# A change to a kernel

A Trainium2 kernel in raw Bass. Each change is traced through the code before it is run; then its result is given, and at the end why.

## The inputs

From the reference program:

~~~python
D_MODEL = 1024
BATCH = 1
SEQ = 1024
DEPTH = 1
D_MIX = D_MODEL
ATTN_HEADS = 8
ATTN_KV_HEADS = 2
ATTN_HEAD_DIM = 64
ATTN_GROUP = ATTN_HEADS // ATTN_KV_HEADS
WINDOW = 128
BLOCK = 128
N_BUCKETS = 32
MAX_DISTANCE = 128
GDN_HEADS = 4
GDN_HEAD_DIM = 128
CONV_K = 5
CHUNK = 64
N_DIR = 2
D_FF = 4 * D_MODEL
EPS = 1e-6
ATTN_Q = ATTN_HEADS * ATTN_HEAD_DIM
ATTN_KV = ATTN_KV_HEADS * ATTN_HEAD_DIM
GDN_W = GDN_HEADS * GDN_HEAD_DIM
D_IN = ATTN_Q + 2 * ATTN_KV + 4 * GDN_W + 2 * N_DIR * GDN_HEADS
SPLIT_POINTS = (ATTN_Q,
                ATTN_Q + ATTN_KV,
                ATTN_Q + 2 * ATTN_KV,
                ATTN_Q + 2 * ATTN_KV + 3 * GDN_W,
                ATTN_Q + 2 * ATTN_KV + 4 * GDN_W,
                ATTN_Q + 2 * ATTN_KV + 4 * GDN_W + N_DIR * GDN_HEADS)
FOX_HEADS = 8
FOX_HEAD_DIM = 64
FOX_WIDTH = FOX_HEADS * FOX_HEAD_DIM
DIFF_HEADS = 4
DIFF_QK_DIM = 64
DIFF_V_DIM = 2 * DIFF_QK_DIM
DIFF_WIDTH = DIFF_HEADS * DIFF_V_DIM
N_BRANCHES = 2
def setup_inputs(seed=0):
    out = dict(first_inputs(seed))
    for name, value in second_inputs(seed + 1).items():
        if name != "x":
            out[name + "_2"] = value
    return out
def setup_inputs(seed=0):
    import zlib
    import numpy as np
    out = dict(_drawn_inputs(seed))
    spreads = {}
    factors = {'norm_mix_w': 3.206,
     'attn_sink': 64.0,
     'gdn_norm_w': 5.08,
     'norm_ffn_w': 7.595,
     'lambda_q1_2': 64.0,
     'lambda_k1_2': 5.27,
     'lambda_q2_2': 36.08,
     'lambda_k2_2': 27.096}
    for name, (base, spread) in spreads.items():
        noise = np.random.default_rng([zlib.crc32(name.encode()), seed]).standard_normal(out[name].shape)
        drawn = base * np.exp(spread * noise) if base else spread * noise
        out[name] = __import__('jax').numpy.asarray(drawn.astype(out[name].dtype))
    for name, factor in factors.items():
        out[name] = (out[name] * factor).astype(out[name].dtype)
    return out
~~~

## The kernel

This version passes the check below. Parts that the changes do not touch are left out, as marked.

~~~python
import math
from contextlib import ExitStack
import numpy as np
import concourse.bass as bass
from concourse import mybir
ACT = mybir.ActivationFunctionType
ALU = mybir.AluOpType
F32 = mybir.dt.float32
F32R = mybir.dt.float32r
BF16 = mybir.dt.bfloat16
AX_X = mybir.AxisListType.X
P = 128
S, D = 1024, 1024
NT = S // P
KT = D // P
H8, HD = 8, 64
GH, GD = 4, 128
CONV = 5
# ... lines 19 to 25 left out
(N_ATT, N_CONV, N_Z, N_AB, N_OUT1, N_FFN, N_FOX, N_FGT, N_ZA, N_GA, N_QB, N_VB, N_ZB, N_GB, N_BR, N_OUT2, N_END) = (
    0, 6, 18, 22, 23, 31, 95, 107, 108, 112, 122, 130, 134, 138, 144, 152, 160)
# ... lines 28 to 32 left out
C_SEL = C_SIN + S
C_OH = C_SEL + H8 * P
C_ALL = C_OH + 512
V_MIX, V_FFN, V_FIN, V_PRE, V_POST, V_GDN, V_SUB, V_CONV = 0, 8, 16, 24, 32, 40, 41, 42
V_ROWS = V_CONV + 12 * CONV
# ... lines 38 to 73 left out
def build(nc, a, out):
    ctx = ExitStack()
    with ctx:
        used = []
        def sb(name, shape, dt, at):
            size = int(np.prod(shape[1:])) * (2 if dt == BF16 else 4)
            assert at * 1024 + size <= 212832, name
            used.append(name)
            return nc.alloc_sbuf_tensor_at(name, list(shape), dt, offset=16512 + int(at * 1024))
        spent = []
        def sem(name):
            return ctx.enter_context(nc.semaphore(name))
        def mixer_sem(name):
            spent.append(sem(name))
            return spent[-1]
# ... lines 89 to 91 left out
        def dram(name, shape):
            return nc.dram_tensor(name, list(shape), F32, kind="Internal").ap()
        hT = sb("hT", [P, KT, S], F32, 0)
        XAh, XAl = sb("XAh", [P, 4, S], F32R, 32), sb("XAl", [P, 4, S], F32R, 48)
        XBh, XBl = sb("XBh", [P, 4, S], F32R, 64), sb("XBl", [P, 4, S], F32R, 80)
        def xh(k):
            return (XAh if k < 4 else XBh)[:, k % 4]
        def xl(k):
            return (XAl if k < 4 else XBl)[:, k % 4]
        Wraw = sb("Wraw", [P, 2, KT, P], F32, 96)
        Wh, Wl = sb("Wh", [P, 2, KT, P], F32R, 104), sb("Wl", [P, 2, KT, P], F32R, 112)
        K0 = 120
        ident = sb("ident", [P, P], F32, K0)
        ones = sb("ones", [P, P], F32, K0 + 0.5)
        tri = sb("tri", [P, 4, P], F32, K0 + 1)
        pv = sb("pv", [P, V_ROWS], F32, K0 + 3)
        eps = sb("eps", [P, 2], F32, K0 + 3.5)
        negm = sb("negm", [P, 64], F32, K0 + 3.75)
        sums = sb("sums", [P, 64], F32, K0 + 4)
        rden = sb("rden", [P, 64], F32, K0 + 4.25)
        diagb = sb("diagb", [P, P], BF16, K0 + 4.5)
        identb = sb("identb", [P, P], BF16, K0 + 4.75)
        rows = sb("rows", [P, 32], F32, K0 + 5)
        lam = sb("lam", [P, 8], F32, K0 + 5.25)
        abT = sb("abT", [P, NT, 16], F32, K0 + 5.5)
# ... lines 117 to 120 left out
        small = sb("small", [P, 2, 64], F32, K0 + 7)
        R = 128
# ... lines 123 to 128 left out
        PS = ctx.enter_context(nc.psum_tensor("PS", [P, 8, 512], F32))
        def pair(s):
            return PS[:, 2 * s:2 * s + 2, :].rearrange("p b n -> p (b n)")
        w_in = [sem("w_in0"), sem("w_in1")]
        slot_open = sem("slot_open")
        w_ready = sem("w_ready")
        mm_done = sem("mm_done")
        ps_free = sem("ps_free")
# ... lines 137 to 141 left out
        def pairs(eng, n0, count, body):
            with eng.Fori(0, count // 2) as i:
                for s in range(2):
                    body(i * 2 + (n0 + s), i * 2 + s, (n0 + s) % 2)
        def each(n0, count, body):
            for j in range(count):
                body(n0 + j, j, (n0 + j) % 2)
# ... lines 149 to 153 left out
        def cols(w, c0, width=P):
            return w.rearrange("(k p) f -> p k f", p=P)[:, :, c0:c0 + width]
        def load_group(sp, n0, count, w, c0, loop=True):
# ... lines 157 to 200 left out
        def product(pe, n, slot, xs, x_ready=None):
# ... lines 202 to 212 left out
        model = [(k, xh(k), xl(k)) for k in range(KT)]
        half_done, half_free = sem("half_done"), sem("half_free")
# ... lines 215 to 230 left out
        def fill_quota(step, part, steps, tiles):
            at = [(2 * step + part + i) * 48 * tiles // (2 * steps) for i in range(2)]
            return at[1] - at[0]
        def fill_halves(step, steps, tiles):
            lo, hi = step * 48 * tiles // steps, (step + 1) * 48 * tiles // steps
            return range(lo // 24, hi // 24)
# ... lines 237 to 250 left out
        sq_done, sq_used, acc_done, ms_done, root_done, xn_done, xh_done, x_ready = [
            sem(x) for x in ("sq_done", "sq_used", "acc_done", "ms_done", "root_done", "xn_done", "xh_done", "x_ready")]
        def norm_act(act, r, split_out):
            for k in range(KT):
                if 8 * r + k >= 2:
                    act.wait_ge(sq_used, 8 * r + k - 1)
                act.activation(sq[:, k % 2], hT[:, k], ACT.Square).then_inc(sq_done, 1)
            act.wait_ge(ms_done, r + 1)
            act.activation(rstd[:], pair(3), ACT.Sqrt, scale=1.0 / D, bias=eps[:, 0:1]).then_inc(root_done, 1)
            if split_out is not None:
                for k in range(KT):
                    act.wait_ge(xn_done, 8 * split_out + k + 1)
                    act.activation(xh(k), xn[:, k % 2], ACT.Copy).then_inc(xh_done, 1)
        def norm_pe(pe, r):
            pe.wait_ge(acc_done, r + 1)
            for b in range(2):
                mm = pe.matmul(PS[:, 6 + b, :], ones[:], acc[:, b * 512:(b + 1) * 512], start=True, stop=True)
            mm.then_inc(ms_done, 1)
# ... lines 269 to 299 left out
        spill, x_back, store_in = sem("spill"), sem("x_back"), sem("store_in")
        x_scr = dram("x_scr", [P, KT, S])
        z_scr = dram("z_scr", [4, P, S])
        gate_scr = dram("gate_scr", [16, P, S])
        line_scr = dram("line_scr", [P, H8, 512])
# ... lines 305 to 322 left out
        def pe_phase0(pe):
# ... lines 324 to 326 left out
            for g in range(2 * KT):
                k, half, bank = g // 2, g % 2, g % 4
# ... lines 329 to 336 left out
        def act_phase0(act):
            for g in range(0, 2 * KT, 2):
                act.wait_ge(xT_done, g + 1)
                act.activation(hT[:, g // 2, 0:512], PS[:, g % 4], ACT.Copy).then_inc(xT_act, 1)
        def dve_phase0(dve):
# ... lines 342 to 345 left out
            dve.tensor_copy(pv[:], PS[:, 7, 0:V_ROWS])
            for g in range(1, 2 * KT, 2):
                dve.wait_ge(xT_done, g + 1)
                dve.tensor_copy(hT[:, g // 2, 512:1024], PS[:, g % 4]).then_inc(xT_dve, 1)
# ... lines 350 to 372 stand in the diff
                    pool.wait_ge(mm_done, j - 1)
                pool.tensor_copy(Wh[:, j % 2], Wraw[:, j % 2])
# ... lines 375 to 380 stand in the diff
            pool.wait_ge(mm_done, N_AB - 1)
            pool.tensor_copy(Wh[:, s, :, 0:16], Wraw[:, s, :, 0:16])
            pool.drain()
# ... lines 384 to 486 stand in the diff
                pe.wait_ge(w_exp, u + 1)
# ... lines 488 to 608 stand in the diff
        eg = sb("eg", [P, 5, 64], F32, 27)
        gate = sb("gate", [P, NT, 8], F32, 28.25)
        beta = sb("beta", [P, NT, 8], F32, 28.5)
# ... lines 612 to 618 stand in the diff
            "turned", "squared", "summed", "root", "khat", "v_copied", "khat_turned", "kT_copied")]
        def sp_phase3(sp):
            load_group(sp, N_OUT1, 2, a["w_out"], 0, loop=False)
# ... lines 622 to 627 stand in the diff
            return x.unsqueeze(2).to_broadcast([P, x.shape[-1], n])
        def heads(x):
            return x.rearrange("p (h c) -> p h c", c=GD)
        def pe_phase3(pe):
# ... lines 632 to 656 left out
        def act_phase3(act):
# ... lines 658 to 870 left out
        def dve_phase4(dve):
            for p in range(NP2):
# ... lines 873 to 902 left out
                for e in range(2):
# ... lines 904 to 907 left out
                    for d in range(2):
                        dve.wait_ge(d_s[d], s + 1)
                        dve.wait_ge(d_sd[d], s + 1)
                        dve.tensor_tensor(St[d][:], St[d][:], heads(bank(d, 2)), ALU.add).then_inc(d_st[d], 1)
                    dve.drain()
                    for d in range(2):
                        dve.wait_ge(d_o2[d], s + 1)
                        dve.tensor_tensor(t1[e][d][:], t1[e][d][:], heads(bank(d, 3)), ALU.add).then_inc(d_t1[d], 1)
        zT = sb("zT", [P, 4, S], F32, R)
        on = sb("on", [P, 2, 512], F32, 23)
        yg = sb("yg", [P, 2, 512], F32, R + 64)
        msq = sb("msq", [P, 2, 512], F32, R + 68)
        p_on, p_sq, p_ss, p_root, p_n, p_t, p_y, p_hi, p_lo = [mixer_sem("post_" + x) for x in (
            "scaled", "squared", "summed", "root", "normed", "turned", "gated", "hi", "lo")]
        def sp_phase5(sp):
# ... lines 923 to 928 stand in the diff
                act.activation(msq[:, t % 2], on[:, t % 2], ACT.Square).then_inc(p_sq, 1)
                act.wait_ge(p_ss, t + 1)
                act.activation(ss[:, 4 * t:4 * t + 4], ss[:, 4 * t:4 * t + 4], ACT.Sqrt, scale=1.0 / GD, bias=eps[:, 0:1]
                               ).then_inc(p_root, 1)
                act.wait_ge(p_y, t + 1)
                act.activation(XBh[:, :, t * P:(t + 1) * P], heads(yg[:, t % 2]), ACT.Copy).then_inc(p_hi, 1)
        def pe_phase5(pe):
# ... lines 936 to 940 left out
        def dve_phase5(dve):
            dve.wait_ge(z_back, 16)
            def scale(t):
# ... lines 944 to 964 left out
        def sp_phase6(sp):
# ... lines 966 to 1093 left out
        def dve_phase10(dve):
# ... lines 1095 to 1101 left out
            dve.drain()
            dve.tensor_tensor(lf[:, 1], lf[:, 0], lf[:, 1], ALU.subtract)
            dve.drain()
            dve.tensor_tensor_scan(cum[:], lf[:, 2], lf[:, 1], 0.0, ALU.mult, ALU.add)
        aS = sb("aS", [P, 2, S], F32, R + 56)
        gbuf = sb("gbuf", [P, 2, S], F32, R + 64)
# ... lines 1108 to 1112 left out
        gate_out = [late_sem("gate_out0"), late_sem("gate_out1")]
# ... lines 1114 to 1116 left out
        first_piece = [0]
        for u in range(UF):
# ... lines 1119 to 1130 stand in the diff
            def spread(h, half, p):
                if p:
                    pe.wait_ge(f_pt, p)
                if half or h:
                    pe.wait_ge(f_cbc, 2 * h + half)
                pe.matmul(PS[:, 6], sel[:, h * P:(h + 1) * P], cum[:, half * 512:(half + 1) * 512],
                          start=True, stop=True).then_inc(f_cb, 1)
            def scores(u):
# ... lines 1139 to 1148 left out
            def turn(u, c, w, spreads):
# ... lines 1150 to 1159 left out
            def values(u, c, w):
# ... lines 1161 to 1190 left out
        def act_phase11(act):
            def spread_copy(h, half):
# ... lines 1193 to 1195 left out
                act.activation(cB[:, h % 2, half * 512:(half + 1) * 512], PS[:, 6], ACT.Copy).then_inc(f_cbc, 1)
            def exps(u):
                w = (u % NT + 1) * P
                act.wait_ge(f_red, u + 1)
                act.activation(aS[:, u % 2, 0:w], aS[:, u % 2, 0:w], ACT.Exp, bias=negm[:, u:u + 1], scale=-1.0,
                               accum_out=sums[:, u:u + 1]).then_inc(f_exp, 1)
# ... lines 1202 to 1204 left out
            for u in range(UF):
                h, i = divmod(u, NT)
                for c, w in pieces(i):
                    p = first_piece[u] + c
                    if c == 0 and i in (5, 6) and h < H8 - 1:
                        spread_copy(h + 1, i - 5)
# ... lines 1211 to 1217 stand in the diff
            def maxes(u):
                h, i = divmod(u, NT)
                w = (i + 1) * P
                dve.wait_ge(f_s, u + 1)
                if i == 0:
                    dve.wait_ge(f_cbc, 2 * h + 2)
                if u >= 2:
                    dve.wait_ge(f_t, first_piece[u - 1])
                dve.tensor_tensor_reduce(aS[:, u % 2, 0:w], pair(1 + u % 2)[:, 0:w], cB[:, h % 2, 0:w], 1.0, BIG,
                                         ALU.add, ALU.min, negm[:, u:u + 1]).then_inc(f_red, 1)
            def copies(u, c, w):
                p = first_piece[u] + c
                dve.wait_ge(f_t, p + 1)
                if p >= 2:
                    dve.wait_ge(f_pv, p - 1)
                dve.tensor_copy(aPT[:, p % 2, 0:w * P], PS[:, 6, 0:w * P]).then_inc(f_pt, 1)
            def norm(h):
                us = slice(h * NT, h * NT + NT)
                dve.wait_ge(f_exp, h * NT + NT)
                dve.reciprocal(rden[:, us], sums[:, us])
                dve.drain()
                dve.wait_ge(f_pv, first_piece[h * NT + NT])
                dve.tensor_tensor(otok[:, :, h * HD:(h + 1) * HD], PS[:, 7].rearrange("p (i c) -> p i c", c=HD),
                                  bc(rden[:, us], HD), ALU.mult).then_inc(f_norm, 1)
# ... lines 1242 to 1312 left out
        def dve_phase12(dve):
# ... lines 1314 to 1318 left out
            for g in range(8):
                dst = (Qb if g < 4 else Kb)[:, g % 4]
# ... lines 1321 to 1338 left out
        def dve_phase13(dve):
# ... lines 1340 to 1344 left out
            dve.drain()
            dve.sem_inc(lam_dot, 1)
            dve.wait_ge(lam_exp, 1)
            dve.tensor_tensor(lam[:, 4:5], lam[:, 3:4], lam[:, 2:3], ALU.subtract)
            dve.drain()
# ... lines 1350 to 1357 left out
        DIFF_FILL = list(range(N_ZB, N_BR))
        def sp_phase14(sp):
            load_range(sp, N_ZB + 2, N_BR + 2)
# ... lines 1361 to 1367 stand in the diff
            def scores(u):
                h, i = divmod(u, NT)
                for m in range(2):
                    r = slice(HD * m, HD * m + HD)
# ... lines 1372 to 1378 left out
            def turn(u, c, w):
                p = first_piece[u] + c
                if c == 0:
                    pe.wait_ge(b_pd, u + 1)
                if p >= 1:
                    pe.wait_ge(b_pt, p)
                for b in range(w):
                    k = 4 * c + b
                    mm = pe.transpose(PS[:, 6, b * P:(b + 1) * P], bP[0][:, u % 2, k * P:(k + 1) * P], ident[:])
                mm.then_inc(b_t, 1)
            def values(u, c, w):
# ... lines 1390 to 1413 left out
        def act_phase14(act):
            def exps(u):
                w = (u % NT + 1) * P
                for m in range(2):
# ... lines 1418 to 1422 left out
                    act.activation(bP[m][:, u % 2, 0:w], pair(1 + m)[:, 0:w], ACT.Exp,
                                   bias=negm[:, 2 * u + m:2 * u + m + 1], scale=-1.0,
                                   accum_out=sums[:, 2 * u + m:2 * u + m + 1]).then_inc(b_exp, 1)
            exps(0)
            for u in range(UD):
                for c, w in pieces(u % NT):
                    p = first_piece[u] + c
# ... lines 1430 to 1436 stand in the diff
        def dve_phase14(dve):
            def maxes(u):
                w = (u % NT + 1) * P
                for m in range(2):
                    dve.wait_ge(b_s, 2 * u + m + 1)
                    dve.tensor_reduce(negm[:, 2 * u + m:2 * u + m + 1], pair(1 + m)[:, 0:w], AX_X, ALU.min
                                      ).then_inc(b_red, 1)
            def combine(u):
# ... lines 1445 to 1447 left out
                dve.drain()
                dve.scalar_tensor_tensor(small[:, 0, u:u + 1], rden[:, 2 * u + 1:2 * u + 2], lam[:, 5:6],
                                         sums[:, 2 * u:2 * u + 1], ALU.mult, ALU.mult)
                dve.drain()
                dve.scalar_tensor_tensor(bP[0][:, u % 2, 0:w], bP[1][:, u % 2, 0:w], small[:, 0, u:u + 1],
                                         bP[0][:, u % 2, 0:w], ALU.mult, ALU.add).then_inc(b_pd, 1)
            def copies(u, c, w):
                p = first_piece[u] + c
                dve.wait_ge(b_t, p + 1)
                if p >= 2:
                    dve.wait_ge(b_pv, p - 1)
                dve.tensor_copy(bPT[:, p % 2, 0:w * P], PS[:, 6, 0:w * P]).then_inc(b_pt, 1)
            def norm(g):
                h, half = divmod(g, 2)
                dve.wait_ge(b_pv, first_piece[4 * g + 4])
                dve.tensor_tensor(bO[:, 4 * half:4 * half + 4, h * P:(h + 1) * P], heads(PS[:, 7]),
                                  bc(rden[:, 8 * g:8 * g + 8:2], P), ALU.mult).then_inc(b_norm, 1)
# ... lines 1465 to 1592 left out
        def pe_phase20(pe):
            for g in range(2 * NT):
                t, half = divmod(g, 2)
# ... lines 1596 to 1614 left out
        def nothing(eng):
            pass
        def run(eng, phases):
            for k, phase in enumerate(phases):
                phase(eng)
                barrier(eng, k)
# ... lines 1621 to 1649 stand in the diff
_VECTORS = ("norm_mix_w", "norm_ffn_w", "norm_final_w", "g_pre_2", "g_post_2", "gdn_norm_w", "g_subln_2", "gdn_a_log",
            "gdn_dt_bias", "attn_sink", "b_forget_2", "lambda_q1_2", "lambda_k1_2", "lambda_q2_2", "lambda_k2_2")
_MATRICES = ("w_in", "conv_w", "w_out", "w_ffn_in", "w_ffn_out", "w_in_2", "w_out_2")
# ... lines 1653 to 1673 left out
~~~

## The check

Each version is built for the chip and then run in the instruction-level simulator with its race detector on. The run must end, and the outputs must be finite and agree with the reference within bounds. A version can fail by a data race, a semaphore race, a deadlock, NaN or inf, wrong values, a read of memory that it has not written, or a refusal by the build. The simulator fills memory that was never written with NaN and refuses most reads of bytes that still belong to an earlier tile. The race detector takes semaphore waits and drains, with what follows from them, as order. Queue order serves between TensorE's matmuls and transposes, except in the row-tile case below; on another engine it does not order a compute instruction's write after an earlier compute instruction's read, whatever the distance. It also counts as data races, when nothing orders them, two engines on one PSUM bank and 32-partition quadrant, reads included; two matmuls from different row tiles of one tiling mode into one bank and quadrant; and two Pool instructions in which different Q7 cores both read or both write the same 16 partitions, the cores being counted from each operand's start partition. A wait on an engine's compute instruction covers its earlier compute instructions. Most reads of SBUF or PSUM bytes last written under another tensor's name are refused, padding included.

## Change 1, to the kernel above

~~~diff
--- before.py
+++ after.py
@@ -350,23 +350,61 @@
             dve.wait_ge(par_in, N_PAR)
         Craw = sb("Craw", [P, 12, S], F32, R)
         attT = sb("attT", [P, 6, S], F32, R + 48)
-        cpad = sb("cpad", [P, S + 4], F32, R + 72)
+        cpad = [sb("cpad0", [P, S + 4], F32, R + 72), sb("cpad1", [P, S + 4], F32, 27)]
         conv_done, z_out = sem("conv_done"), sem("z_out")
+        ab_sb, ab_t = sem("ab_copied"), sem("ab_turned")
         q_view = a["w_in"][:, 0:512].rearrange("(k p) (a j f) -> a j p k f", p=P, a=2, f=HD)
+        q_in = [sem(f"q_in{j}") for j in range(4)]
+        bias = sb("bias", [P, H8, 3 * P], F32, 0)
+        wS = sb("wS", [P, 2, 3 * P], F32, 12)
+        wPT = sb("wPT", [P, 2, 3 * P], F32, R + 76.0625)
+        wV = sb("wV", [P, NT, P], F32, 15)
+        wO = sb("wO", [P, 2, 512], F32, 19)
+        aO = sb("aO", [P, 2, 512], F32, 23)
+        onehot = sb("onehot", [33, 512], F32, R + 40)
+        relb = sb("relb", [33, H8], F32, R + 42)
+        line = sb("line", [H8, 512], F32, R + 43)
+        att_scr = dram("att_scr", [P, 4, S])
+        oh_in, relb_ok, line_ps, line_sb, line_out, bias_in, att_out = [mixer_sem(x) for x in (
+            "oh_in", "relb_ok", "line_ps", "line_sb", "line_out", "bias_in", "att_out")]
+        wv_ps, wv_sb = mixer_sem("wv_ps"), mixer_sem("wv_sb")
+        w_s, w_red, w_exp, w_t, w_pt, w_pv, w_sink, w_esink, w_norm, w_ot, w_out = [mixer_sem("band_" + x) for x in (
+            "scores", "max", "exp", "pT", "pT_copied", "pv", "sink_less_max", "sink_exp", "normed", "oT", "copied")]
+        UW = NT * H8
+        BAND_FILL = list(range(N_CONV, N_AB + 1))
+        def band(n):
+            lo, hi = max(n - 1, 0), min(n + 2, NT)
+            return lo, hi, (lo - n + 1) * P, (hi - n + 1) * P
+        def ended_tiles(step):
+            return [m // 2 for m in fill_halves(step, UW, len(BAND_FILL)) if m % 2 == 1]
+        conv_at = {}
+        for u in range(UW):
+            for f in ended_tiles(u):
+                if f < 12:
+                    for tap in range(CONV):
+                        conv_at.setdefault(u + 1 + tap // 2, []).append((f, tap))
         def sp_phase1(sp):
             sp.dma_start(x_scr, hT[:]).then_inc(spill, 16)
+            sp.dma_start(onehot[:], a["consts"][0:33, C_OH:C_OH + 512]).then_inc(oh_in, 16)
+            sp.dma_start(relb[0:32, :], a["rel_bias"]).then_inc(oh_in, 16)
             for j in range(4):
                 if j >= 2:
                     sp.wait_ge(w_ready, j - 1)
                 for half in range(2):
                     sp.dma_start(Wraw[:, j % 2, :, half * HD:(half + 1) * HD], q_view[half, j]).then_inc(q_in[j], 16)
+            sp.wait_ge(line_sb, 1)
+            sp.dma_start(line_scr.rearrange("q h c -> h q c"), line[:].unsqueeze(1).to_broadcast([H8, P, 512])
+                         ).then_inc(line_out, 16)
             load_group(sp, N_ATT + 4, 2, a["w_in"], 512, loop=False)
+            sp.wait_ge(line_out, 16)
+            sp.wait_ge(spill, 16)
+            sp.wait_ge(x_ready, KT)
+            sp.dma_start(bias[:], bass.AP(line_scr.tensor, 127, [[H8 * 512 - 1, P], [512, H8], [1, 3 * P]])).then_inc(bias_in, 16)
             load_group(sp, N_CONV, 16, a["w_in"], QKV0)
             load_tile(sp, N_AB, N_AB % 2, cols(a["w_in"], AB0, 16)).then_inc(w_in[N_AB % 2], 16)
-        q_in = [sem(f"q_in{j}") for j in range(4)]
         def pool_phase1(pool):
-            pool.memset(cpad[:, 0:2], 0.0)
-            pool.memset(cpad[:, S + 2:S + 4], 0.0)
+            pool.memset(cpad[0][:, 0:2], 0.0)
+            pool.memset(cpad[0][:, S + 2:S + 4], 0.0)
             for j in range(4):
                 pool.wait_ge(q_in[j], 32)
                 if j >= 2:
@@ -375,6 +413,10 @@
                 pool.drain()
                 pool.tensor_tensor(Wl[:, j % 2], Wraw[:, j % 2], Wh[:, j % 2].bitcast(F32), ALU.subtract
                                    ).then_inc(w_ready, 1)
+            pool.wait_ge(spill, 16)
+            pool.wait_ge(x_ready, KT)
+            pool.memset(cpad[1][:, 0:2], 0.0)
+            pool.memset(cpad[1][:, S + 2:S + 4], 0.0)
             split(pool, 4, N_AB)
             s = N_AB % 2
             pool.wait_ge(w_in[s], landed(N_AB))
@@ -384,103 +426,29 @@
             pool.tensor_tensor(Wl[:, s, :, 0:16], Wraw[:, s, :, 0:16], Wh[:, s, :, 0:16].bitcast(F32), ALU.subtract
                                ).then_inc(w_ready, 1)
         def pe_phase1(pe):
-            norm_pe(pe, 0)
-            def body(n, j, slot):
-                product(pe, n, slot, model, (lambda k: pe.wait_ge(x_ready, k + 1)) if isinstance(n, int) and n == 0 else None)
-            each(0, 6, body)
-            pairs(pe, N_CONV, 16, body)
-            pe.wait_ge(w_ready, N_AB + 1)
-            pe.wait_ge(ps_free, N_AB)
-            s = N_AB % 2
-            for t in range(NT):
-                c = 0
-                for k in range(KT):
-                    for x, w in ((xh(k), Wh), (xl(k), Wh), (xh(k), Wl)):
-                        mm = pe.matmul(PS[:, 2 * s, t * 16:(t + 1) * 16], x[:, t * P:(t + 1) * P], w[:, s, k, 0:16],
-                                       start=(c == 0), stop=(c == 3 * KT - 1))
-                        c += 1
-            mm.then_inc(mm_done, 1)
-        def act_phase1(act):
-            norm_act(act, 0, 0)
-            act.wait_ge(spill, 16)
-            for j in range(6):
-                act.wait_ge(mm_done, j + 1)
-                act.activation(attT[:, j], pair(j % 2), ACT.Copy, scale=-0.125 if j < 4 else 1.0).then_inc(ps_free, 1)
-            for j in range(12):
-                act.wait_ge(mm_done, N_CONV + j + 1)
-                if j >= 1:
-                    act.wait_ge(conv_done, j)
-                act.activation(cpad[:, 2:S + 2], pair(j % 2), ACT.Copy).then_inc(ps_free, 1)
-                if j >= 1:
-                    act.activation(Craw[:, j - 1], Craw[:, j - 1], ACT.Silu)
-            act.wait_ge(conv_done, 12)
-            act.activation(Craw[:, 11], Craw[:, 11], ACT.Silu)
-            for j in range(4):
-                act.wait_ge(mm_done, N_Z + j + 1)
-                if j >= 1:
-                    act.wait_ge(z_out, 16 * j)
-                act.activation(cpad[:, 2:S + 2], pair(j % 2), ACT.Silu).then_inc(ps_free, 1)
-                act.wait_ge(ps_free, N_Z + j + 1)
-                act.dma_start(z_scr[j], cpad[:, 2:S + 2]).then_inc(z_out, 16)
-            act.wait_ge(z_out, 64)
-        def dve_phase1(dve):
-            norm_dve(dve, 0, V_MIX, 0)
-            for j in range(12):
-                dve.wait_ge(ps_free, N_CONV + j + 1)
-                for tap in range(CONV):
-                    w = pv[:, V_CONV + 12 * tap + j:V_CONV + 12 * tap + j + 1]
-                    x = cpad[:, tap:tap + S]
-                    if tap == 0:
-                        ins = dve.tensor_scalar(Craw[:, j], x, w, None, ALU.mult)
-                    else:
-                        dve.drain()
-                        ins = dve.scalar_tensor_tensor(Craw[:, j], x, w, Craw[:, j], ALU.mult, ALU.add)
-                ins.then_inc(conv_done, 1)
-            dve.wait_ge(mm_done, N_AB + 1)
-            dve.tensor_copy(abT[:].rearrange("p t c -> p (t c)"), PS[:, 2 * (N_AB % 2), 0:NT * 16]).then_inc(ps_free, 1)
-        bias = sb("bias", [P, H8, 3 * P], F32, 0)
-        wS, wP = sb("wS", [P, 2, 3 * P], F32, 12), sb("wP", [P, 2, 3 * P], F32, 15)
-        wPT = sb("wPT", [P, 2, 3 * P], F32, 18)
-        wV = sb("wV", [P, NT, P], F32, 21)
-        wO = sb("wO", [P, 2, 512], F32, 25)
-        onehot = sb("onehot", [33, 512], F32, 29)
-        relb = sb("relb", [33, H8], F32, 31)
-        line = sb("line", [H8, 512], F32, R + 77)
-        oh_in, relb_ok, line_ps, line_sb, line_out, bias_in = [mixer_sem(x) for x in (
-            "oh_in", "relb_ok", "line_ps", "line_sb", "line_out", "bias_in")]
-        wv_ps, wv_sb = mixer_sem("wv_ps"), mixer_sem("wv_sb")
-        w_s, w_red, w_exp, w_t, w_pt, w_pv, w_sink, w_esink, w_norm, w_ot, w_hi, w_lo = [mixer_sem("band_" + x) for x in (
-            "scores", "max", "exp", "pT", "pT_copied", "pv", "sink_less_max", "sink_exp", "normed", "oT", "hi", "lo")]
-        UW = NT * H8
-        def band(n):
-            lo, hi = max(n - 1, 0), min(n + 2, NT)
-            return lo, hi, (lo - n + 1) * P, (hi - n + 1) * P
-        def sp_phase2(sp):
-            sp.wait_ge(spill, 16)
-            sp.dma_start(onehot[:], a["consts"][0:33, C_OH:C_OH + 512]).then_inc(oh_in, 16)
-            sp.dma_start(relb[0:32, :], a["rel_bias"]).then_inc(oh_in, 16)
-            sp.wait_ge(line_sb, 1)
-            sp.dma_start(line_scr.rearrange("q h c -> h q c"), line[:].unsqueeze(1).to_broadcast([H8, P, 512])
-                         ).then_inc(line_out, 16)
-            sp.wait_ge(line_out, 16)
-            sp.dma_start(bias[:], bass.AP(line_scr.tensor, 127, [[H8 * 512 - 1, P], [512, H8], [1, 3 * P]])).then_inc(bias_in, 16)
-        def pe_phase2(pe):
             pe.wait_ge(oh_in, 32)
             pe.wait_ge(relb_ok, 1)
-            pe.matmul(PS[0:H8, 7, :], relb[:], onehot[:], start=True, stop=True).then_inc(line_ps, 1)
+            pe.matmul(PS[0:H8, 4, :], relb[:], onehot[:], start=True, stop=True).then_inc(line_ps, 1)
+            norm_pe(pe, 0)
+            each(0, 6, lambda n, j, slot: product(
+                pe, n, slot, model, (lambda k: pe.wait_ge(x_ready, k + 1)) if n == 0 else None))
+            pe.wait_ge(ps_free, 6)
             for half in range(2):
                 for t in range(4):
-                    mm = pe.transpose(PS[:, half, t * P:(t + 1) * P], attT[:, 5, (4 * half + t) * P:(4 * half + t + 1) * P],
+                    mm = pe.transpose(PS[:, 6 + half, t * P:(t + 1) * P], attT[:, 5, (4 * half + t) * P:(4 * half + t + 1) * P],
                                       ident[:])
                 mm.then_inc(wv_ps, 1)
-            pe.wait_ge(wv_sb, 2)
+            fill = fill_product(pe, BAND_FILL, 0)
+            def fill_in(step, part):
+                for _ in range(fill_quota(step, part, UW, len(BAND_FILL))):
+                    next(fill)
             def scores(u):
                 n, h = divmod(u, H8)
                 lo, hi, _, _ = band(n)
                 rows_ = slice(HD * (h // 4), HD * (h // 4) + HD)
                 if u >= 2:
                     pe.wait_ge(w_red, u - 1)
-                pe.matmul(PS[:, u % 2, 0:(hi - lo) * P], attT[rows_, h % 4, n * P:(n + 1) * P],
+                pe.matmul(PS[:, 2 + u % 2, 0:(hi - lo) * P], attT[rows_, h % 4, n * P:(n + 1) * P],
                           attT[rows_, 4, lo * P:hi * P], start=True, stop=True).then_inc(w_s, 1)
             def turn(u):
                 lo, hi, _, _ = band(u // H8)
@@ -488,121 +456,188 @@
                 if u >= 2:
                     pe.wait_ge(w_pt, u - 1)
                 for b in range(hi - lo):
-                    mm = pe.transpose(PS[:, 4 + u % 2, b * P:(b + 1) * P], wP[:, u % 2, b * P:(b + 1) * P], ident[:])
+                    mm = pe.transpose(PS[:, 4 + u % 2, b * P:(b + 1) * P], wS[:, u % 2, b * P:(b + 1) * P], ident[:])
                 mm.then_inc(w_t, 1)
             def values(u):
                 n, h = divmod(u, H8)
                 lo, hi, _, _ = band(n)
                 pe.wait_ge(w_pt, u + 1)
-                if h == 0 and n >= 2:
-                    pe.wait_ge(w_norm, n - 1)
+                if u == 0:
+                    pe.wait_ge(wv_sb, 2)
+                elif h == 0:
+                    pe.wait_ge(w_norm, n)
                 for b in range(lo, hi):
-                    mm = pe.matmul(PS[:, 6 + n % 2, h * HD:(h + 1) * HD], wPT[:, u % 2, (b - lo) * P:(b - lo + 1) * P],
+                    mm = pe.matmul(PS[:, 6, h * HD:(h + 1) * HD], wPT[:, u % 2, (b - lo) * P:(b - lo + 1) * P],
                                    wV[:, b, HD * (h // 4):HD * (h // 4) + HD], start=(b == lo), stop=(b == hi - 1))
                 mm.then_inc(w_pv, 1)
             def turn_out(n):
                 pe.wait_ge(w_norm, n + 1)
-                if n >= 2:
-                    pe.wait_ge(w_lo, n - 1)
+                if n == 0:
+                    pe.wait_ge(wv_sb, 2)
+                else:
+                    pe.wait_ge(w_out, n)
                 for k in range(4):
-                    mm = pe.transpose(PS[:, 2 + n % 2, k * P:(k + 1) * P], wO[:, n % 2, k * P:(k + 1) * P], ident[:])
+                    mm = pe.transpose(PS[:, 7, k * P:(k + 1) * P], wO[:, n % 2, k * P:(k + 1) * P], ident[:])
                 mm.then_inc(w_ot, 1)
-            for u in range(UW + 2):
-                if u < UW:
-                    scores(u)
-                if 1 <= u <= UW:
-                    turn(u - 1)
-                if u >= 2:
-                    values(u - 2)
-                if u >= 14 and (u - 14) % H8 == 0:
-                    turn_out((u - 14) // H8)
+            scores(0)
+            for u in range(UW):
+                if u + 1 < UW:
+                    scores(u + 1)
+                fill_in(u, 0)
+                turn(u)
+                fill_in(u, 1)
+                if u:
+                    values(u - 1)
+                if u % H8 == 2 and u > H8:
+                    turn_out(u // H8 - 1)
+            values(UW - 1)
+            pe.wait_ge(ab_sb, 1)
+            pe.wait_ge(w_pt, UW)
+            for t in range(NT):
+                mm = pe.transpose(PS[:, 4, t * 16:(t + 1) * 16], cpad[0][0:16, 2 + t * P:2 + (t + 1) * P], ident[0:16, 0:16])
+            mm.then_inc(ab_t, 1)
             turn_out(NT - 1)
-        def act_phase2(act):
+        def act_phase1(act):
             act.wait_ge(line_ps, 1)
-            act.activation(line[:], PS[0:H8, 7, :], ACT.Copy).then_inc(line_sb, 1)
+            act.activation(line[:], PS[0:H8, 4, :], ACT.Copy).then_inc(line_sb, 1)
+            norm_act(act, 0, 0)
+            act.wait_ge(spill, 16)
+            for j in range(6):
+                act.wait_ge(mm_done, j + 1)
+                act.activation(attT[:, j], pair(j % 2), ACT.Copy, scale=-0.125 if j < 4 else 1.0).then_inc(ps_free, 1)
             for half in range(2):
                 act.wait_ge(wv_ps, half + 1)
-                act.activation(wV[:, 4 * half:4 * half + 4], PS[:, half].rearrange("p (t c) -> p t c", c=P), ACT.Copy
+                act.activation(wV[:, 4 * half:4 * half + 4], PS[:, 6 + half].rearrange("p (t c) -> p t c", c=P), ACT.Copy
                                ).then_inc(wv_sb, 1)
-            for u in range(UW + 1):
-                if u < UW:
-                    lo, hi, _, _ = band(u // H8)
-                    act.wait_ge(w_red, u + 1)
-                    if u >= 2:
-                        act.wait_ge(w_t, u - 1)
-                    act.activation(wP[:, u % 2, 0:(hi - lo) * P], wS[:, u % 2, 0:(hi - lo) * P], ACT.Exp,
-                                   bias=negm[:, u:u + 1], scale=-1.0, accum_out=sums[:, u:u + 1]).then_inc(w_exp, 1)
-                if u >= 1 and u % 2 == 1:
-                    band_copy(act, u - 1)
-                if u % H8 == 0 and u:
-                    n = u // H8 - 1
+            def evict(m):
+                f, b = divmod(m, 2)
+                n = N_CONV + f
+                if b:
+                    act.wait_ge(mm_done, n + 1)
+                else:
+                    act.wait_ge(half_done, f + 1)
+                    if 2 <= f < 14:
+                        act.wait_ge(conv_done, f - 1)
+                    elif f >= 14:
+                        act.wait_ge(z_out, 16 * (f - 13))
+                rows_ = slice(0, 16 if f == 16 else P)
+                act.activation(cpad[f % 2][rows_, 2 + 512 * b:514 + 512 * b], PS[rows_, b, :],
+                               ACT.Silu if 12 <= f < 16 else ACT.Copy).then_inc(ps_free if b else half_free, 1)
+                if b and f >= 12:
+                    act.wait_ge(half_free, f + 1)
+                    act.wait_ge(ps_free, n + 1)
+                    if f < 16:
+                        act.dma_start(z_scr[f - 12], cpad[f % 2][:, 2:S + 2]).then_inc(z_out, 16)
+                    else:
+                        act.sem_inc(ab_sb, 1)
+            def exps(u):
+                lo, hi, _, _ = band(u // H8)
+                act.wait_ge(w_red, u + 1)
+                act.activation(wS[:, u % 2, 0:(hi - lo) * P], wS[:, u % 2, 0:(hi - lo) * P], ACT.Exp,
+                               bias=negm[:, u:u + 1], scale=-1.0, accum_out=sums[:, u:u + 1]).then_inc(w_exp, 1)
+            def copy_out(n):
+                act.wait_ge(w_ot, n + 1)
+                if n >= 2:
+                    act.wait_ge(att_out, 16 * (n - 1))
+                act.activation(aO[:, n % 2], PS[:, 7], ACT.Copy).then_inc(w_out, 1)
+                act.wait_ge(w_out, n + 1)
+                act.dma_start(att_scr[:, :, n * P:(n + 1) * P], aO[:, n % 2].rearrange("p (k c) -> p k c", c=P)
+                              ).then_inc(att_out, 16)
+            exps(0)
+            for u in range(UW):
+                if u + 1 < UW:
+                    exps(u + 1)
+                if u % H8 == 7:
+                    n = u // H8
                     act.wait_ge(w_sink, n + 1)
                     act.activation(small[:, n % 2, 0:8], small[:, n % 2, 0:8], ACT.Exp).then_inc(w_esink, 1)
-                if u >= 16 and u % H8 == 0:
-                    out_hi(act, u // H8 - 2)
-            out_hi(act, NT - 1)
-        def out_hi(act, n):
-            act.wait_ge(w_ot, n + 1)
-            act.activation(XAh[:, :, n * P:(n + 1) * P], PS[:, 2 + n % 2].rearrange("p (k c) -> p k c", c=P), ACT.Copy
-                           ).then_inc(w_hi, 1)
-        def band_copy(eng, u):
-            lo, hi, _, _ = band(u // H8)
-            w = (hi - lo) * P
-            eng.wait_ge(w_t, u + 1)
-            if u >= 2:
-                eng.wait_ge(w_pv, u - 1)
-            if u >= 1:
-                eng.wait_ge(w_pt, u)
-            dst, src = wPT[:, u % 2, 0:w], PS[:, 4 + u % 2, 0:w]
-            ins = eng.activation(dst, src, ACT.Copy) if u % 2 == 0 else eng.tensor_copy(dst, src)
-            ins.then_inc(w_pt, 1)
-        def dve_phase2(dve):
+                if u % H8 == 3 and u > H8:
+                    copy_out(u // H8 - 1)
+                for m in fill_halves(u, UW, len(BAND_FILL)):
+                    evict(m)
+                for f, tap in conv_at.get(u - 1, []):
+                    if tap == CONV - 1:
+                        act.wait_ge(conv_done, f + 1)
+                        act.activation(Craw[:, f], Craw[:, f], ACT.Silu)
+            copy_out(NT - 1)
+            act.wait_ge(z_out, 64)
+            act.wait_ge(att_out, 16 * NT)
+        def dve_phase1(dve):
             dve.memset(relb[32:33, :], 1.0).then_inc(relb_ok, 1)
+            norm_dve(dve, 0, V_MIX, 0)
             dve.tensor_scalar(rows[:, 24:32], rows[:, 16:24], -1.0, None, ALU.mult)
             dve.drain()
             dve.wait_ge(bias_in, 16)
-            for u in range(UW + 1):
-                if u < UW:
-                    n, h = divmod(u, H8)
-                    lo, hi, c0, c1 = band(n)
-                    dve.wait_ge(w_s, u + 1)
-                    if u >= 2:
-                        dve.wait_ge(w_exp, u - 1)
-                    dve.tensor_tensor_reduce(wS[:, u % 2, 0:(hi - lo) * P], PS[:, u % 2, 0:(hi - lo) * P],
-                                             bias[:, h, c0:c1], 1.0, rows[:, 24 + h:25 + h], ALU.add, ALU.min,
-                                             negm[:, u:u + 1]).then_inc(w_red, 1)
-                if u >= 1 and u % 2 == 0:
-                    band_copy(dve, u - 1)
+            def conv(f, tap):
+                w = pv[:, V_CONV + 12 * tap + f:V_CONV + 12 * tap + f + 1]
+                x = cpad[f % 2][:, tap:tap + S]
+                if tap == 0:
+                    dve.wait_ge(ps_free, N_CONV + f + 1)
+                    dve.wait_ge(half_free, f + 1)
+                    dve.tensor_scalar(Craw[:, f], x, w, None, ALU.mult)
+                else:
+                    dve.drain()
+                    ins = dve.scalar_tensor_tensor(Craw[:, f], x, w, Craw[:, f], ALU.mult, ALU.add)
+                    if tap == CONV - 1:
+                        ins.then_inc(conv_done, 1)
+            def maxes(u):
+                n, h = divmod(u, H8)
+                lo, hi, c0, c1 = band(n)
+                dve.wait_ge(w_s, u + 1)
+                if u >= 2:
+                    dve.wait_ge(w_t, u - 1)
+                dve.tensor_tensor_reduce(wS[:, u % 2, 0:(hi - lo) * P], PS[:, 2 + u % 2, 0:(hi - lo) * P],
+                                         bias[:, h, c0:c1], 1.0, rows[:, 24 + h:25 + h], ALU.add, ALU.min,
+                                         negm[:, u:u + 1]).then_inc(w_red, 1)
+            def copies(u):
+                lo, hi, _, _ = band(u // H8)
+                w = (hi - lo) * P
+                dve.wait_ge(w_t, u + 1)
+                if u >= 2:
+                    dve.wait_ge(w_pv, u - 1)
+                dve.tensor_copy(wPT[:, u % 2, 0:w], PS[:, 4 + u % 2, 0:w]).then_inc(w_pt, 1)
+            def sink_less_max(n):
+                us = slice(n * H8, n * H8 + H8)
+                dve.wait_ge(w_red, n * H8 + H8)
+                if n >= 2:
+                    dve.wait_ge(w_esink, n - 1)
+                dve.tensor_tensor(small[:, n % 2, 0:8], rows[:, 16:24], negm[:, us], ALU.add).then_inc(w_sink, 1)
+            def denominators(n):
+                us = slice(n * H8, n * H8 + H8)
+                dve.wait_ge(w_esink, n + 1)
+                dve.wait_ge(w_exp, n * H8 + H8)
+                dve.tensor_tensor(sums[:, us], sums[:, us], small[:, n % 2, 0:8], ALU.add)
+                dve.drain()
+                dve.reciprocal(rden[:, us], sums[:, us])
+                dve.drain()
+            def norm(n):
+                dve.wait_ge(w_pv, n * H8 + H8)
+                if n >= 2:
+                    dve.wait_ge(w_ot, n - 1)
+                dve.tensor_tensor(wO[:, n % 2].rearrange("p (h c) -> p h c", c=HD),
+                                  PS[:, 6].rearrange("p (h c) -> p h c", c=HD),
+                                  rden[:, n * H8:n * H8 + H8].unsqueeze(2).to_broadcast([P, H8, HD]), ALU.mult
+                                  ).then_inc(w_norm, 1)
+            maxes(0)
+            for u in range(UW):
+                if u + 1 < UW:
+                    maxes(u + 1)
+                if u % H8 == 7:
+                    sink_less_max(u // H8)
                 if u % H8 == 0 and u:
-                    n = u // H8 - 1
-                    us = slice(n * H8, n * H8 + H8)
-                    dve.wait_ge(w_red, u)
-                    dve.tensor_tensor(small[:, n % 2, 0:8], rows[:, 16:24], negm[:, us], ALU.add).then_inc(w_sink, 1)
-                    dve.wait_ge(w_esink, n + 1)
-                    dve.wait_ge(w_exp, u)
-                    dve.tensor_tensor(sums[:, us], sums[:, us], small[:, n % 2, 0:8], ALU.add)
-                    dve.drain()
-                    dve.reciprocal(rden[:, us], sums[:, us])
-                    dve.drain()
-                if u % H8 == 3 and u > 8:
-                    band_norm(dve, u // H8 - 1)
-                if u % H8 == 1 and u > 16:
-                    out_lo(dve, u // H8 - 2)
-            band_norm(dve, NT - 1)
-            out_lo(dve, NT - 2)
-            out_lo(dve, NT - 1)
-        def band_norm(dve, n):
-            dve.wait_ge(w_pv, n * H8 + H8)
-            if n >= 2:
-                dve.wait_ge(w_ot, n - 1)
-            dve.tensor_tensor(wO[:, n % 2].rearrange("p (h c) -> p h c", c=HD),
-                              PS[:, 6 + n % 2].rearrange("p (h c) -> p h c", c=HD),
-                              rden[:, n * H8:n * H8 + H8].unsqueeze(2).to_broadcast([P, H8, HD]), ALU.mult
-                              ).then_inc(w_norm, 1)
-        def out_lo(dve, n):
-            dve.wait_ge(w_hi, n + 1)
-            dve.tensor_tensor(XAl[:, :, n * P:(n + 1) * P], PS[:, 2 + n % 2].rearrange("p (k c) -> p k c", c=P),
-                              XAh[:, :, n * P:(n + 1) * P].bitcast(F32), ALU.subtract).then_inc(w_lo, 1)
+                    denominators(u // H8 - 1)
+                if u % H8 == 1 and u > H8:
+                    norm(u // H8 - 1)
+                taps = conv_at.get(u, [])
+                for x in taps[:1]:
+                    conv(*x)
+                copies(u)
+                for x in taps[1:]:
+                    conv(*x)
+            denominators(NT - 1)
+            norm(NT - 1)
+            dve.wait_ge(ab_t, 1)
+            dve.tensor_copy(abT[:].rearrange("p t c -> p (t c)"), PS[:, 4, 0:NT * 16])
         oacc = sb("oacc", [P, NT, 512], F32, 0)
         masks = sb("masks", [P, 2, LEVELS, P], F32, 16)
         sqt = sb("sqt", [P, 2 * 512], F32, 23)
@@ -612,7 +647,7 @@
         gt = sb("gt", [P, 3, 64], F32, 28.75)
         ktok = sb("ktok", [P, NT, 512], F32, R + 48)
         nrm = sb("nrm", [P, NT, 8], F32, 29.5)
-        mask_in, z_back = mixer_sem("mask_in"), mixer_sem("z_back")
+        mask_in, z_back, att_back = mixer_sem("mask_in"), mixer_sem("z_back"), mixer_sem("att_back")
         g_abs, g_exp, g_ln, g_sum, g_done, g_ps, g_eg = [mixer_sem("gate_" + x) for x in (
             "x", "exp", "ln", "softplus", "done", "sums", "exp_sums")]
         t_qkv, t_sq, t_ss, t_root, t_khat, t_v, t_back, t_kT = [mixer_sem("prep_" + x) for x in (
@@ -622,6 +657,8 @@
             sp.dma_start(masks[:], a["consts"][:, C_MASK:C_MASK + 2 * LEVELS * P].rearrange(
                 "p (d n c) -> p d n c", d=2, n=LEVELS)).then_inc(mask_in, 16)
             sp.wait_ge(mask_in, 16)
+            sp.dma_start(XAl[:].bitcast(F32), att_scr).then_inc(att_back, 16)
+            sp.wait_ge(att_back, 16)
         def pool_phase3(pool):
             pool.memset(oacc[:], 0.0)
         def bc(x, n):
@@ -923,6 +960,11 @@
             sp.dma_start(zT[:], z_scr.rearrange("j p t -> p j t")).then_inc(z_back, 16)
         def pool_phase5(pool):
             split(pool, N_OUT1, N_OUT1 + 2)
+            for k in range(4):
+                pool.tensor_copy(XAh[:, k], XAl[:, k].bitcast(F32))
+            pool.drain()
+            for k in range(4):
+                pool.tensor_tensor(XAl[:, k], XAl[:, k].bitcast(F32), XAh[:, k].bitcast(F32), ALU.subtract)
         def act_phase5(act):
             for t in range(NT):
                 act.wait_ge(p_on, t + 1)
@@ -1119,12 +1161,13 @@
             first_piece.append(first_piece[-1] + len(pieces(u % NT)))
         FOX_STEPS = first_piece[-1]
         FOX_FILL = list(range(N_ZA, N_QB))
+        F_FOX, F_DIFF = len(BAND_FILL), len(BAND_FILL) + len(FOX_FILL)
         def sp_phase11(sp):
             load_range(sp, N_ZA + 2, N_QB + 2)
         def pool_phase11(pool):
             split(pool, N_ZA + 2, N_QB + 2)
         def pe_phase11(pe):
-            fill = fill_product(pe, FOX_FILL, 0)
+            fill = fill_product(pe, FOX_FILL, F_FOX)
             def fill_in(step, part):
                 for _ in range(fill_quota(step, part, FOX_STEPS, len(FOX_FILL))):
                     next(fill)
@@ -1211,7 +1254,7 @@
                     if c == 0 and u + 1 < UF:
                         exps(u + 1)
                     for m in fill_halves(p, FOX_STEPS, len(FOX_FILL)):
-                        fill_evict(act, N_ZA, 0, m, gbuf, lambda j: z_scr[j] if j < 4 else gate_scr[j - 4], gate_out, 0)
+                        fill_evict(act, N_ZA, F_FOX, m, gbuf, lambda j: z_scr[j] if j < 4 else gate_scr[j - 4], gate_out, 0)
             for s in range(2):
                 act.wait_ge(gate_out[s], 8 * len(FOX_FILL))
         def dve_phase11(dve):
@@ -1361,7 +1404,7 @@
         def pool_phase14(pool):
             split(pool, N_ZB + 2, N_BR + 2)
         def pe_phase14(pe):
-            fill = fill_product(pe, DIFF_FILL, len(FOX_FILL))
+            fill = fill_product(pe, DIFF_FILL, F_DIFF)
             def fill_in(step, part):
                 for _ in range(fill_quota(step, part, DIFF_STEPS, len(DIFF_FILL))):
                     next(fill)
@@ -1430,7 +1473,7 @@
                     if c == 0 and u + 1 < UD:
                         exps(u + 1)
                     for m in fill_halves(p, DIFF_STEPS, len(DIFF_FILL)):
-                        fill_evict(act, N_ZB, len(FOX_FILL), m, gbuf,
+                        fill_evict(act, N_ZB, F_DIFF, m, gbuf,
                                    lambda j: z_scr[j] if j < 4 else gate_scr[GATES_A + j - 4], gate_out, len(FOX_FILL))
             for s in range(2):
                 act.wait_ge(gate_out[s], 8 * (len(FOX_FILL) + len(DIFF_FILL)))
@@ -1621,29 +1664,29 @@
         block = ctx.enter_context(nc.Block())
         @block.sync
         def _(sp):
-            run(sp, (sp_phase0, sp_phase1, sp_phase2, sp_phase3, nothing, sp_phase5, sp_phase6,
+            run(sp, (sp_phase0, sp_phase1, sp_phase3, nothing, sp_phase5, sp_phase6,
                       sp_phase7, nothing, sp_phase9, sp_phase10, sp_phase11, sp_phase12, sp_phase13,
                       sp_phase14, sp_phase15, nothing, sp_phase17, sp_phase18, nothing, sp_phase20))
         @block.gpsimd
         def _(pool):
-            run(pool, (nothing, pool_phase1, nothing, pool_phase3, pool_phase4, pool_phase5,
+            run(pool, (nothing, pool_phase1, pool_phase3, pool_phase4, pool_phase5,
                       pool_phase6, pool_phase7, nothing, pool_phase9, nothing, pool_phase11, pool_phase12,
                       nothing, pool_phase14, nothing, nothing, pool_phase17, pool_phase18, nothing,
                       nothing))
         @block.tensor
         def _(pe):
-            run(pe, (pe_phase0, pe_phase1, pe_phase2, pe_phase3, pe_phase4, pe_phase5, pe_phase6,
+            run(pe, (pe_phase0, pe_phase1, pe_phase3, pe_phase4, pe_phase5, pe_phase6,
                       pe_phase7, pe_phase8, pe_phase9, pe_phase10, pe_phase11, pe_phase12, pe_phase13,
                       pe_phase14, pe_phase15, nothing, pe_phase17, pe_phase18, pe_phase19, pe_phase20))
         @block.scalar
         def _(act):
-            run(act, (act_phase0, act_phase1, act_phase2, act_phase3, act_phase4, act_phase5, nothing,
+            run(act, (act_phase0, act_phase1, act_phase3, act_phase4, act_phase5, nothing,
                       act_phase7, act_phase8, act_phase9, act_phase10, act_phase11, act_phase12,
                       act_phase13, act_phase14, act_phase15, act_phase16, act_phase17, act_phase18,
                       act_phase19, act_phase20))
         @block.vector
         def _(dve):
-            run(dve, (dve_phase0, dve_phase1, dve_phase2, dve_phase3, dve_phase4, dve_phase5,
+            run(dve, (dve_phase0, dve_phase1, dve_phase3, dve_phase4, dve_phase5,
                       dve_phase6, dve_phase7, dve_phase8, dve_phase9, dve_phase10, dve_phase11,
                       dve_phase12, dve_phase13, dve_phase14, dve_phase15, dve_phase16, dve_phase17,
                       nothing, dve_phase19, dve_phase20))
~~~

### Trace

1. Hunks in order.
   - Phase 1 takes over the windowed attention of phase 2. `cpad` becomes two buffers (R+72 and 27). `bias`, `wS`, `wV`, `wO`, `aO` sit in 0..27, `wPT` at R+76.0625, `onehot`/`relb`/`line` at R+40..45. New are `att_scr` and the semaphores `ab_sb`, `ab_t`, `att_out`, `w_out`; `z_out` is kept.
   - `sp_phase1` and `pool_phase1` gain the line/bias DMAs and the memsets of `cpad[1]`.
   - `pe_phase1` uses bank 4 for the line, 6/7 for V, 2/3 for scores, 4/5 for P transposes, 6 for values, 7 for output turns, and 0/1 for the fill of 17 tiles.
   - `act_phase1` and `dve_phase1` are rescheduled with `conv_at`, `evict`, `copy_out`.
   - Phase 3 loads `XAl` from `att_scr`; phase 5 splits it on Pool.
   - Fill bases become `F_FOX`=17 and `F_DIFF`=31; phase 2 leaves the lists.

2. Space. `wPT` ends at 128+76.0625+3 = 207.0625 KiB = 212032 bytes, under 212832. `cpad0` ends at R+76.0157, below `wPT`. In the hT area: bias 0..12, wS ..15, wV ..19, wO ..23, aO ..27, cpad1 ..31.02. No two overlap.

3. Is hT still read when these are written? `bias` is loaded after `spill` 16 and `x_ready` KT; DVE waits `bias_in`; Pool waits both before `memset(cpad[1]...)`; ACT waits `spill` and reaches `wV` through `mm_done`, which needs `x_ready`. Closed. The edges of `cpad[1]` reach DVE through Pool's later `w_ready`, PE and ACT's `ps_free`. The norm scratch placement is in left-out lines, so its relation to `onehot` at R+40 is not judged.

4. `line` and `onehot` lie in Craw rows 10 and 11. Their readers end before `line_out`, then `bias_in`, which DVE waits for before any `conv`. Closed.

5. PSUM. Bank 4: the line is read by ACT before its `ps_free` increments; PE waits `ps_free` 6. Banks 0..3: the same wait. Bank 6: `values(8)` waits `w_norm` 1, raised by `norm(0)`. Bank 7: `turn_out(n)` waits `w_out` n. Final `PS[:, 4, ...]`: `w_pt` 64 covers the last copy. No conflict is found.

6. Does the loop deadlock? First trips: PE `scores(0)`, `scores(1)`, the fill, `turn(0)` on `w_exp` 1; ACT `exps(0)` needs `maxes(0)`, which needs `scores(0)`. Trip 9: `values(8)` needs `norm(0)`, which needs `w_pv` 8 from `values(7)`, issued by PE in trip 8. Trip 8: `denominators(0)` needs `w_esink` 1, from ACT trip 7 after `exps(8)`; `maxes(8)` stands before `sink_less_max(0)` in DVE trip 7. Last trip: `ab_sb` comes after half 33 in ACT trip 63; PE waits for it after `values(63)`. No cycle appears.

7. Fill counts: 17*48 = 816 steps over 64 trips, about 12.75 a trip, so a half ends every 1.88 trips and a tile every 3.76. `fill_halves(63)` ends at 34 halves. Tile f=2 waits `conv_done` 1; its conv predecessor finishes three trips after its tile ended, before half 0 of f ends. The total of `ps_free` is 6+17 = 23, as before. The inside of `fill_product` is left out; whether it takes its slot from n or from a base that is now odd cannot be read.

8. N_AB by fill: only columns 0:16 are rewritten, the others keep tile 20's finite weights, and `rows_` takes 16 output rows. `cpad[0][0:16, ...]` is turned through `ident[0:16, 0:16]`, giving token-major output. Values close.

9. `wS` in place: `maxes(u)` waits `w_t` u-1, so `turn(u-2)` is over. `wPT`: `copies(u)` waits `w_pv` u-1. `small` is rewritten after `w_esink` n-1 and after drains in `denominators`. These close.

10. Now `att_out`. In `copy_out(n)`: `act.wait_ge(att_out, 16 * (n - 1))` for n>=2, then a write of `aO[:, n % 2]`, then `act.dma_start(att_scr...)...then_inc(att_out, 16)`. It runs at u = 11 (n=0), 19 (n=1), 27 (n=2).
    - At u=11: no wait; DMA 0 issued. At u=19: no wait; DMA 1 issued. Nothing before u=27 waits for DMA 0.
    - At u=27: wait 16, with 32 possible increments from two DMAs outstanding.
    Can DMA 1's increments meet the wait meant for DMA 0? The Trainium skill on DMA says that up to 16 engines each post +1 independently, that completion is not first-in-first-out per issuing engine, and that two DMAs in flight on one semaphore let a wait pass before the earlier one has landed; it asks for one semaphore per in-flight slot. Both DMAs here are on ACT's queue, so the queue gives no order. Could another chain order DMA 1 behind DMA 0? `w_ot`, `w_norm` and `w_pv` derive from compute only; none waits on `att_out`. The suspicion stands: `wait_ge(att_out, 16)` can be met by different increments, and `aO[:, 0]` may be rewritten while DMA 0 reads it.

11. `z_out` likewise. Halves 24..27 issue the stores of f=12 and f=13 with no wait between (`2 <= f < 14` waits `conv_done`). Half 28 (f=14) then runs `act.wait_ge(z_out, 16 * (f - 13))` = 16 with both outstanding, before writing `cpad[0]`. f=15 waits 32 with stores 13 and 14 open. The replaced code waited `16 * j` before each next store, so one was in flight. Same fault, later.

12. Remaining sharing: `oh_in` has two DMAs but its wait is the full 32; `q_in` has one semaphore per tile; `gate_out` is a pair, one per slot. `w_in` is a pair too. Those close.

13. Phases 3 and 5: `XAl[:].bitcast(F32)` from `att_scr` follows the final `att_out` 128 wait and the barrier, and is itself waited for. Pool copies to `XAh`, drains, then subtracts in place. Legal for Pool, SBUF only.

14. Ranking: step 10 is met first, at trip 27; step 11 follows near trip 55. The ambiguity is structural, since both DMAs are unawaited at the wait on every schedule. The companion overwrite is a data race, but the wait itself is what is met by different increments. The forecast is a semaphore race on `att_out`.

Verdict before the run: it fails with a semaphore race (chance of passing: 14 in 100).

### Result

The version failed with a semaphore race.

~~~text
SemaphoreRace: Activation (I-11505) waits for semaphore $146 att_out >= 16, which can be met by Activation (I-11430) (incremented it to 16) and also by Activation (I-11468) (incremented it to 32): on hardware the wait may pass after either.
~~~

## Trying a fix

Step 10 found it: `att_out >= 16` (I-11505) is the wait in `copy_out(2)`; I-11430 and I-11468 are the unordered stores 0 and 1. A repair must order each store's issue after its predecessor's completion. Step 11's `z_out` slip is mended likewise, without new semaphores.

~~~diff
--- before.py
+++ after.py
@@ -519,6 +519,4 @@
                     if 2 <= f < 14:
                         act.wait_ge(conv_done, f - 1)
-                    elif f >= 14:
-                        act.wait_ge(z_out, 16 * (f - 13))
                 rows_ = slice(0, 16 if f == 16 else P)
                 act.activation(cpad[f % 2][rows_, 2 + 512 * b:514 + 512 * b], PS[rows_, b, :],
@@ -528,4 +526,6 @@
                     act.wait_ge(ps_free, n + 1)
                     if f < 16:
+                        if f >= 13:
+                            act.wait_ge(z_out, 16 * (f - 12))
                         act.dma_start(z_scr[f - 12], cpad[f % 2][:, 2:S + 2]).then_inc(z_out, 16)
                     else:
@@ -538,8 +538,8 @@
             def copy_out(n):
                 act.wait_ge(w_ot, n + 1)
-                if n >= 2:
-                    act.wait_ge(att_out, 16 * (n - 1))
                 act.activation(aO[:, n % 2], PS[:, 7], ACT.Copy).then_inc(w_out, 1)
                 act.wait_ge(w_out, n + 1)
+                if n >= 1:
+                    act.wait_ge(att_out, 16 * n)
                 act.dma_start(att_scr[:, :, n * P:(n + 1) * P], aO[:, n % 2].rearrange("p (k c) -> p k c", c=P)
                               ).then_inc(att_out, 16)
~~~

Before store n, exactly 16*n increments have been issued, so no other increment can meet the wait; `z_out` follows the same count. The wait before store n-1 already covers store n-2, so reusing `aO` or `cpad` is safe, tile 16 included. The totals 128 and 64 stand, and no space is added. A DMA completes without ACT, so no cycle arises. The remaining risk is a later hidden fault, such as the odd fill base `F_FOX`. Chance of passing: 77 in 100.

The patched version passed the check.

The run confirms the cause for `att_out`; the patched version was not run on a chip. The `z_out` edits passed with it but were not tested alone. The patch cures the fault with more order than needed, giving up two stores in flight. "A repair must order each store's issue after its predecessor's completion" is too strong: a semaphore per buffer slot would also serve. The feared `F_FOX` fault did not show.

## Why change 1 failed

The deciding rule is the Trainium skill's DMA page: a store's engines post their increments separately, and completion is not FIFO per issuing engine. Beside a counted store's increments, an uncounted increment is safe only when ordered after the wait or after the increments that the wait counted.

The replaced code protected `z_out` by waiting `16 * j` before each next Silu and store.

On a chip, ACT could rewrite `aO[:, 0]` while store 0 still reads it, corrupting `att_scr`; how often is not run.

The trace in hindsight. Step 10 decided it: its trips 11, 19 and 27 recount, and so does its wait against 32 possible increments. Step 11 found the same slip in `z_out`; half 28 falls in trip 54, in line with step 14's "near trip 55". The failing run named only `att_out`, so the `z_out` race is not confirmed by a run, though the patched version mends it too.

Step 3 left the norm scratch open and step 7 the slot choice in `fill_product`. The patched version leaves both as they were and passes, so the check finds no fault there. Step 12's closing of `gate_out` and `w_in` rests partly on left-out lines.

To carry over. At each wait, count the DMAs on its semaphore that can be open, as when a change double-buffers a store's source. If the wait asks for less than all of them give, an increment of a later one can meet it, unless that increment is ordered after the ones that the wait counts.
